# A change to a kernel

A Trainium2 kernel in raw Bass. Each change is traced through the code before it is run; then its result is given, and at the end why.

## The inputs

From the reference program:

~~~python
D_MODEL = 1024
BATCH = 1
SEQ = 256
DEPTH = 2
MEM_LEN = 256
BRANCH_WIDTH = D_MODEL // 2
N_BRANCH = 4
RWKV_HEAD_DIM = 64
RWKV_HEADS = BRANCH_WIDTH // RWKV_HEAD_DIM
RWKV_LORA = 64
RWKV_GN_EPS = 64e-5
MLA_NOPE = 64
MLA_ROPE = 32
MLA_V = 64
MLA_HEADS = BRANCH_WIDTH // MLA_V
MLA_Q_LORA = 3 * D_MODEL // 8
MLA_KV_LORA = D_MODEL // 4
ROPE_THETA = 10000.0
Q_BLOCK = 128
CONV_KERNEL = 31
XATTN_HEADS = 4
XATTN_HEAD_DIM = BRANCH_WIDTH // XATTN_HEADS
DEEPNORM_ALPHA = (2.0 * DEPTH) ** 0.25
DEEPNORM_BETA = (8.0 * DEPTH) ** -0.25
LN_EPS = 1e-5
RMS_EPS = 1e-6
MASK_VALUE = -1e30
RWKV_SHIFT_COLS = 3 * BRANCH_WIDTH + 2 * RWKV_LORA
SPLIT_SIZES = (
    RWKV_SHIFT_COLS, BRANCH_WIDTH,
    MLA_Q_LORA, MLA_KV_LORA, MLA_ROPE, BRANCH_WIDTH,
    2 * BRANCH_WIDTH, BRANCH_WIDTH,
    BRANCH_WIDTH, BRANCH_WIDTH,
    N_BRANCH * D_MODEL,
)
SPLIT_POINTS = tuple(int(s) for s in np.cumsum(SPLIT_SIZES)[:-1])
IN_COLS = int(sum(SPLIT_SIZES))
CTX_LEN = 256
def setup_inputs(seed=0):
    out = dict(first_inputs(seed))
    for name, value in second_inputs(seed + 1).items():
        if name != "x":
            out[name + "_2"] = value
    return out
def setup_inputs(seed=0):
    import zlib
    import numpy as np
    out = dict(_drawn_inputs(seed))
    spreads = {}
    factors = {'mem': 6.805,
     'b_gate': 8.0,
     'rwkv_w2': 8.0,
     'rwkv_a0': 8.0,
     'rwkv_a2': 2.935,
     'rwkv_k_k': 8.0,
     'rwkv_k_a': 8.0,
     'rwkv_lnx_g': 8.0,
     'rwkv_lnx_b': 8.0,
     'mla_q_norm': 8.0,
     'mla_w_uq': 4.362,
     'mla_kv_norm': 8.0,
     'mla_w_ukv': 3.08,
     'conv_b': 8.0,
     'conv_ln_g': 8.0,
     'conv_ln_b': 8.0,
     'xattn_w_mem_kv': 6.552,
     'b_mod_2': 2.957,
     'g_pre_2': 8.0,
     'g_post_2': 8.0,
     'na_rpb_2': 8.0,
     'swa_sink_2': 8.0}
    for name, (base, spread) in spreads.items():
        noise = np.random.default_rng([zlib.crc32(name.encode()), seed]).standard_normal(out[name].shape)
        drawn = base * np.exp(spread * noise) if base else spread * noise
        out[name] = __import__('jax').numpy.asarray(drawn.astype(out[name].dtype))
    for name, factor in factors.items():
        out[name] = (out[name] * factor).astype(out[name].dtype)
    return out
~~~

## The kernel

This version passes the check below. Parts that the changes do not touch are left out, as marked.

~~~python
import math
from contextlib import ExitStack
import numpy as np
import concourse.bass as bass
from concourse import mybir
F32 = mybir.dt.float32
F32R = mybir.dt.float32r
I32 = mybir.dt.int32
ALU = mybir.AluOpType
ACT = mybir.ActivationFunctionType
AX = mybir.AxisListType
P = 128
D = 1024
# ... lines 14 to 16 left out
DEPTH = 2
W = 512
KW = W // P
HEADS = 8
CHUNK = 64
# ... lines 22 to 36 left out
def stream_of_a_layer():
    def rows(w):
# ... lines 39 to 82 left out
    rows(6)
# ... lines 84 to 86 left out
    rows(7)
    columns_of(7)
    gate(0, 1)
    rows(8)
# ... lines 91 to 106 left out
for _name, _n in (("mu", 13), ("w0", 4), ("a0", 4), ("k_k", 4), ("k_a", 4), ("r_k", 4), ("lnx_g", 4),
                  ("lnx_b", 4), ("q_norm", 3), ("kv_norm", 2), ("conv_w", 4 * CONV_K), ("conv_b", 4),
                  ("conv_ln_g", 4), ("conv_ln_b", 4), ("b_gate", 32)):
    VEC1[_name] = _at
    _at += _n
# ... lines 112 to 119 stand in the diff
NCON = _at
def constants():
    c = np.zeros((P, NCON), np.float32)
    r = np.arange(P)[:, None]
    k = np.arange(P)[None, :]
    def put(name, a):
        c[:, CON[name]:CON[name] + a.shape[1]] = a
# ... lines 127 to 139 stand in the diff
    freq = (10000.0 ** (-np.arange(0, 32, 2, dtype=np.float32) / np.float32(32))).astype(np.float32)
    put("inv_freq", freq[np.arange(P) % 16][:, None])
    put("sum4", r % 32 == np.arange(2)[None, :])
    put("rope_sign", np.where(np.arange(P) % 32 < 16, -1.0, 1.0)[:, None])
# ... lines 144 to 157 left out
def first_model(nc, io, x_tok, mod, early, out=None):
    with ExitStack() as ctx:
        def sb(name, shape, dt=F32):
            return ctx.enter_context(nc.sbuf_tensor("m1_" + name, shape, dt))
# ... lines 162 to 183 left out
        bank = ctx.enter_context(nc.psum_tensor("m1_bank", [P, 8, 512], F32))
        def wk(at, n):
            return work[:, at * T:(at + n) * T]
        def units(at, n):
            return wk(at, n).rearrange("p (u t) -> p u t", t=T)
        def c(name, n=P):
            return con[:, CON[name]:CON[name] + n]
        def v(name, i=0, rows=slice(0, P)):
            return vec[rows, VEC1[name] + i:VEC1[name] + i + 1]
        def A(i):
            return bank[:, 2 + i, :]
        ident = c("ident")
# ... lines 196 to 198 left out
        prob = wk(0, 8)
        probT = wk(8, 8).rearrange("p (b q) -> p b q", q=P)
        qf, kf, vm = units(16, 8), units(24, 8), wk(32, 4).rearrange("p (i c) -> p i c", c=W)
# ... lines 202 to 205 left out
        kmT, vmem = units(56, 4), wk(60, 4).rearrange("p (i c) -> p i c", c=W)
# ... lines 207 to 212 left out
        AR = wk(49, 16).rearrange("p (g i s t) -> p g i s t", g=4, i=2, s=4)
        Bf, Kf = units(65, 4), units(69, 4)
        Btm = hT[:, 14:18, :].rearrange("p u t -> p (u t)").rearrange("p (i c) -> p i c", c=W)
        Ktm = hT[:, 18:22, :].rearrange("p u t -> p (u t)").rearrange("p (i c) -> p i c", c=W)
        Vtm = hT[:, 22:26, :].rearrange("p u t -> p (u t)").rearrange("p (i c) -> p i c", c=W)
        bv = hT[:, 26:30, :]
# ... lines 219 to 228 stand in the diff
        Y = hT[:, 44:48, :].rearrange("p u t -> p (u t)").rearrange("p (i c) -> p i c", c=W)
        Ysq = hT[:, 40:44, :].rearrange("p u t -> p (u t)")
        mg = hT[:, 0:8, :]
        def sgate(t):
            return hT[:, 8:12, :] if t % 2 == 0 else ext[:, 0:4, :]
        yln = hT[:, 12:20, :].rearrange("p u t -> p (u t)").rearrange("p (i c) -> p i c", c=D)
        s = {n: ctx.enter_context(nc.semaphore("m1_" + n)) for n in (
            "slot0 slot1 slot2 slot3 loaded c_in c_act mcol_ps vec_in half_in rows_in x_in out_st panel_used bank_free0 bank_free1 "
            "xT_ps xT_sb xT_split high_in split_in branches_read mem_in conv_h conv_pad conv_sg conv_acc mean_ps cen_in csq_in var_ps "
            "cstd_in cnorm conv_act conv_done lat_sq_in lat_ps lat_std lat_n_in q_ps k_ps v_ps q_sb rope_in v_sb kpe_in "
            "sc_ps sm_in exp_in p_in pt_ps pt_sb o_ps o_done ang_in trig_in mixed tanh_in wa_ps wa_in "
            "kk_in ksq_in knorm_ps knorm_in rwkv_f tm_ps tm_in rk_in bonus_ps prod_ps prod_in pow_ps0 pow_ps1 pow_dve0 pow_dve1 pow_act0 pow_act1 "
            "rv_ps rv_in mt_ps mt_in zt_ps zt_in y_ps y_in st_ps st_in ysq_in ystd_req ystd_in yn_in yt_ps yaff_in rw_done sig_in proj_ps merged "
            "wout_ps ln_var ln_std layer_done").split()}
        slot = [s["slot0"], s["slot1"], s["slot2"], s["slot3"]]
        pow_ps, pow_dve, pow_act = ([s[n + "0"], s[n + "1"]] for n in ("pow_ps", "pow_dve", "pow_act"))
        bank_free = [s["bank_free0"], s["bank_free1"]]
        dve_n, act_n = (8, 9), (6, 5)
# ... lines 247 to 249 left out
        def _(sp):
# ... lines 251 to 253 left out
            sp.dma_start(cosb[:, :].bitcast(I32), io["positions"]).then_inc(s["loaded"], 16)
            sp.dma_start(con[:, :], io["con"]).then_inc(s["loaded"], 16)
# ... lines 256 to 259 left out
            sp.dma_start(early["vec"][:, :], io["vec2"]).then_inc(early["loaded"], 16)
# ... lines 261 to 265 left out
            sp.dma_start(early["mem"][:, :].rearrange("p (i d) -> p i d", d=D), io["ctx"]).then_inc(early["loaded"], 16)
# ... lines 267 to 278 left out
        def _(pe):
            mm = nc.tensor.matmul
            def transpose(out, in_):
                return nc.tensor.transpose(out, in_, ident)
            with pe.Fori(0, DEPTH) as l:
# ... lines 284 to 353 left out
                pe.wait_ge(s["loaded"], 32)
# ... lines 355 to 474 left out
                for half, rhs in ((0, rsq[0:64, 0, :]), (1, pm[64:128, M_L, :])):
                    rows = slice(half * 64, half * 64 + 64)
# ... lines 477 to 482 left out
                pe.wait_ge(s["ksq_in"], l + 1)
                for k in range(KW):
                    last = mm(A(4 + k // 2)[:, (k % 2) * T:(k % 2 + 1) * T], c("head_ones"), rsq[:, k, :],
                              start=True, stop=True)
                last.then_inc(s["knorm_ps"], 1)
# ... lines 488 to 496 left out
                pe.wait_ge(s["rwkv_f"], l + 1)
                for n, src in enumerate((Bf, Kf, pm[:, M_V:M_V + 4, :])):
                    if n == 2:
                        pe.wait_ge(s["tm_in"], 4 * l + 1)
                    for i in range(NT):
                        for k in range(KW):
                            last = transpose(A((2 * n) % 4 + i)[:, k * P:(k + 1) * P], src[:, k, i * P:(i + 1) * P])
                    last.then_inc(s["tm_ps"], 1)
                pe.wait_ge(s["tm_in"], 4 * l + 2)
                pe.wait_ge(s["rk_in"], l + 1)
                for k in range(KW):
                    last = mm(A(4 + k // 2)[:, (k % 2) * T:(k % 2 + 1) * T], c("head_ones"), rsq[:, k, :],
                              start=True, stop=True)
                last.then_inc(s["bonus_ps"], 1)
                for par in range(2):
                    r = slice(64 * par, 64 * par + 64)
                    at = CON["ident"] + 64 * par
                    for i in range(NT):
                        for g in range(4):
# ... lines 516 to 525 stand in the diff
                    k = 2 * l + i
                    pe.wait_ge(s["st_in"], 4 * l + 2 * i + 1)
                    if i:
                        pe.wait_ge(s["y_in"], 2 * l + i)
                    for g in range(4):
# ... lines 531 to 542 stand in the diff
                        elif g == 1:
                            mod_rows(7)
                        elif g == 3 and i == 0:
                            mod_rows(6)
# ... lines 547 to 591 stand in the diff
                    else:
                        gate(0, 1)
                    pe.wait_ge(pow_act[0], k * act_n[0] + 6)
                    pe.wait_ge(pow_dve[1], k * dve_n[1] + 9)
                    chunks = range(2 if i == 0 else 1)
                    for g in range(4):
                        for ch in chunks:
                            rows = slice(64 * ch, 64 * ch + 64)
                            last = mm(A(1 + ch)[:, g * P:(g + 1) * P], UA[rows, g * P:(g + 1) * P],
                                      Btm[rows, i, g * P:(g + 1) * P], start=True, stop=True)
# ... lines 602 to 609 stand in the diff
                        for h in range(HEADS):
                            at = slice(h * 64, (h + 1) * 64)
                            out_ = A(4 + ch)[64 * (h % 2):64 * (h % 2) + 64, (h // 2) * 64:(h // 2 + 1) * 64]
                            mm(out_, Btm[rows, i, at], UV[rows, at], start=h < 2, stop=False, skip_group_check=True)
# ... lines 614 to 621 stand in the diff
                    for ch in range(2):
                        n1 = 2 * i + ch
                        rows = slice(64 * ch, 64 * ch + 64)
                        pe.wait_ge(s["st_in"], 4 * l + n1 + 1)
                        if n1 < 3:
                            for g in range(4):
                                mm(A(4 + ch)[:, g * 64:(g + 1) * 64], MT[:, ch, g, :], S[:, n1 % 2, g, :],
                                   start=False, stop=False, skip_group_check=True)
                            mm(A(4 + ch)[:, 0:T], ident, S[:, n1 % 2, :, :].rearrange("p g v -> p (g v)"),
                               start=False, stop=True, skip_group_check=True).then_inc(s["st_ps"], 1)
                        if ch == 0:
                            pe.wait_ge(s["zt_in"], k + 1)
                        for h in range(HEADS):
                            last = mm(A(3)[rows, h * 64:(h + 1) * 64], AR[:, h // 2, i, 2 + h % 2, rows], S[:, n1 % 2, h // 2, :],
                                      start=False, stop=True, skip_group_check=True)
                    last.then_inc(s["y_ps"], 1)
                    if i == 0:
                        mod_columns(6)
# ... lines 640 to 663 left out
        def _(act):
            a_ = nc.scalar.activation
            act.sem_inc(bank_free[0], 1)
            act.sem_inc(bank_free[1], 1)
# ... lines 668 to 672 left out
            with act.Fori(0, DEPTH) as l:
                def used(name):
                    act.wait_ge(s["panel_used"], l * PANELS1 + PANEL[name] + 1)
                def mod_rows(w):
                    for v in range(2 * w, 2 * w + 2):
                        used(("mod", 2 * v + 1))
                        b = USE[("row", v)][0]
                        a_(mrow[:, (v % 2) * 512:(v % 2 + 1) * 512], bank[:, b, :], ACT.Copy).then_inc(bank_free[b], 1)
                def mod_columns(w):
                    act.wait_ge(s["mcol_ps"], l * PAIRS + w + 1)
                    b = USE[("col", w)][0]
                    a_(mod[:, bass.ds(l * 144 + 16 * w, 16)], bank[:, b, 0:16], ACT.Copy).then_inc(bank_free[b], 1)
                def gate(q, p):
# ... lines 686 to 694 left out
                    if p == 1:
                        act.drain()
                        act.sem_inc(s["sig_in"], 1)
                def high(c_):
                    n = PANEL[("in", c_)]
                    act.wait_ge(slot[n % RING], (l * (PANELS1 // RING) + n // RING + 1) * 16)
                    a_(ws[:, c_ % 3, 0, :], ring[:, n % RING, :], ACT.Copy).then_inc(s["high_in"], 1)
                for n in range(2):
                    used(("mem", n))
                    a_(kmT[:, 2 * n:2 * n + 2, :], bank[:, n, :].rearrange("p (u t) -> p u t", t=T),
                       ACT.Copy).then_inc(bank_free[n], 1)
# ... lines 706 to 710 left out
                for n in range(4):
                    act.wait_ge(s["xT_ps"], 8 * l + n + 1)
                    i, q = n // 2, n % 2
                    a_(xT[:, 4 * q:4 * q + 4, i * P:(i + 1) * P],
                       A(n).rearrange("p (k t) -> p k t", t=P), ACT.Copy).then_inc(s["xT_sb"], 1)
                used(("mem", 3))
                for n in range(2):
                    a_(vmem[:, n, :], bank[:, n, :], ACT.Copy).then_inc(bank_free[n], 1)
                act.wait_ge(s["vec_in"], 32 * (l + 1))
                for n in range(24):
# ... lines 721 to 723 left out
                    a_(hT[:, 2 * n:2 * n + 2, :], bank[:, n % 2, :].rearrange("p (u t) -> p u t", t=T),
                       ACT.Copy if n < 16 else ACT.Silu).then_inc(bank_free[n % 2], 1)
# ... lines 726 to 743 left out
                for n in range(4):
                    act.wait_ge(s["xT_ps"], 8 * l + 4 + n + 1)
                    i, q = n // 2, n % 2
                    a_(xF[:, 4 * q:4 * q + 4, i * P:(i + 1) * P],
                       A(2 + n).rearrange("p (k t) -> p k t", t=P), ACT.Copy).then_inc(s["xT_sb"], 1)
# ... lines 749 to 767 left out
                for a in range(4):
# ... lines 769 to 771 left out
                    for h in range(nh):
                        src = prob[:, h * T:(h + 1) * T] if a < 2 else A(h // 2)[:, (h % 2) * T:(h % 2 + 1) * T]
# ... lines 774 to 801 left out
                act.wait_ge(s["kk_in"], l + 1)
                a_(rsq, kk, ACT.Square).then_inc(s["ksq_in"], 1)
                gate(3, 1)
                act.wait_ge(s["knorm_ps"], l + 1)
                for j in range(2):
                    last = a_(rsq[:, 2 * j:2 * j + 2, :], A(4 + j).rearrange("p (u t) -> p u t", t=T), ACT.Sqrt)
                last.then_inc(s["knorm_in"], 1)
# ... lines 809 to 815 left out
                for n, dst in enumerate((Btm, Ktm, Vtm)):
                    act.wait_ge(s["tm_ps"], 4 * l + n + 1)
                    for i in range(NT):
                        last = a_(dst[:, i, :], A((2 * n) % 4 + i), ACT.Copy)
                    last.then_inc(s["tm_in"], 1)
                act.wait_ge(s["tm_ps"], 4 * l + 4)
# ... lines 822 to 829 stand in the diff
                    if i == 0:
                        gate(7, 1)
                    else:
# ... lines 833 to 848 stand in the diff
                        mod_columns(7)
# ... lines 850 to 856 stand in the diff
                    act.wait_ge(s["y_ps"], k + 1)
                    a_(Y[:, i, :], A(3), ACT.Copy).then_inc(s["y_in"], 1)
                    if i == 0:
# ... lines 860 to 878 left out
        def _(dve):
# ... lines 880 to 885 left out
            dve.sem_inc(s["layer_done"], 1)
            dve.wait_ge(s["loaded"], 32)
# ... lines 888 to 906 left out
            dve.sem_inc(s["ang_in"], 1)
# ... lines 908 to 911 left out
            def over_heads(x, n):
                return x.unsqueeze(1).broadcast_to([x.shape[0], n, x.shape[-1]])
            with dve.Fori(0, DEPTH) as l:
# ... lines 915 to 920 left out
                def merge(q):
# ... lines 922 to 925 left out
                    for j in range(2):
                        to = mg[:, u0 + 2 * j:u0 + 2 * j + 2, :] if t < 2 else sgate(t)[:, 2 * j:2 * j + 2, :]
# ... lines 928 to 933 left out
                    dve.sem_inc(s["merged"], 1)
# ... lines 935 to 956 left out
                dve.sem_inc(s["conv_acc"], 1)
# ... lines 958 to 976 left out
                V.tensor_tensor(conv, conv, over_heads(padded[:, 1, 0:T], KW), ALU.mult).then_inc(s["cnorm"], 1)
# ... lines 978 to 984 left out
                V.tensor_copy(kf[lo, :, :], over_heads(kpe_tmp[lo, 0, :], HEADS)).then_inc(s["kpe_in"], 1)
                for n in range(2):
                    dve.wait_ge(s["q_ps"], 2 * l + n + 1)
                    for j in range(2):
                        b = A(1 + 2 * n + j)
                        hs = slice(4 * n + 2 * j, 4 * n + 2 * j + 2)
# ... lines 991 to 995 left out
                    hs = slice(4 * n, 4 * n + 4)
                    V.tensor_tensor(qf[lo, hs, :], qf[lo, hs, :], rope_tmp[lo, hs, :], ALU.add).then_inc(s["rope_in"], 1)
                dve.wait_ge(s["conv_act"], l + 1)
                V.tensor_tensor(brT[:, 8:12, :], conv, hT[:, U_GC:U_GC + 4, :], ALU.mult).then_inc(s["conv_done"], 1)
                for a in range(4):
# ... lines 1001 to 1003 left out
                    if a < 2:
# ... lines 1005 to 1009 left out
                        V.tensor_reduce(small[:, 0:8], p3, AX.X, ALU.max, negate=True).then_inc(s["sm_in"], 1)
# ... lines 1011 to 1038 left out
                last.then_inc(s["kk_in"], 1)
# ... lines 1040 to 1058 left out
                dve.wait_ge(s["knorm_in"], l + 1)
# ... lines 1060 to 1086 left out
                V.memset(Pp[:, :, :].rearrange("p g (c t) -> p g c t", t=CHUNK)[:, :, :, 0:1], 1.0)
                dve.drain()
                V.tensor_tensor(Kf, k2, Pn, ALU.mult)
                V.tensor_tensor(Pn, sa, Pn, ALU.mult)
                dve.drain()
                V.tensor_tensor(Bf, kk, Pn, ALU.mult)
                for half in range(2):
                    rows = slice(64 * half, 64 * half + 64)
                    V.scalar_tensor_tensor(AR[rows, :, :, half, :].rearrange("p g i t -> p (g i) t"),
                                           kk[rows, :, :].rearrange("p g (i t) -> p (g i) t", t=P), -1.0,
                                           Pp[rows, :, :].rearrange("p g (i t) -> p (g i) t", t=P), ALU.mult, ALU.mult)
                    V.tensor_tensor(AR[rows, :, :, 2 + half, :].rearrange("p g i t -> p (g i) t"),
                                    pm[rows, M_R:M_R + 4, :].rearrange("p g (i t) -> p (g i) t", t=P),
                                    Pi[rows, :, :].rearrange("p g (i t) -> p (g i) t", t=P), ALU.mult)
                Pend = small[:, 96:112].rearrange("p (g c) -> p g c", g=4)
                V.tensor_copy(Pend, Pi[:, :, :].rearrange("p g (c t) -> p g c t", t=CHUNK)[:, :, :, CHUNK - 1])
                V.memset(S[:, 0, :, :], 0.0)
                dve.drain()
                dve.sem_inc(s["rwkv_f"], 1)
# ... lines 1106 to 1108 left out
                dve.sem_inc(s["rk_in"], 1)
                merge(6)
                dve.wait_ge(s["bonus_ps"], l + 1)
                for j in range(2):
                    V.tensor_tensor(bv[:, 2 * j:2 * j + 2, :], A(4 + j).rearrange("p (u t) -> p u t", t=T),
                                    pm[:, M_V + 2 * j:M_V + 2 * j + 2, :], ALU.mult)
                dve.drain()
                dve.wait_ge(s["tm_in"], 4 * l + 3)
# ... lines 1117 to 1154 stand in the diff
                    if i == 0:
                        merge(7)
                    dve.wait_ge(s["mt_ps"], k + 1)
                    for ch in range(2 if i == 0 else 1):
                        last = V.tensor_tensor(MT[:, ch, :, :], four(A(1 + ch)), over_heads(c("head_ones"), 4), ALU.mult)
                    last.then_inc(s["mt_in"], 1)
                    dve.wait_ge(s["zt_ps"], k + 1)
                    for par in range(2):
                        rows = slice(64 * par, 64 * par + 64)
                        last = V.tensor_tensor(AR[rows, :, i, 2 + par, :], four(A(0)[rows, :]), AR[rows, :, i, 2 + par, :], ALU.add)
                    last.then_inc(s["zt_in"], 1)
                    for ch in range(2):
                        n1 = 2 * i + ch
                        if n1 < 3:
                            dve.wait_ge(s["st_ps"], 3 * l + n1 + 1)
                            V.tensor_tensor(S[:, (n1 + 1) % 2, :, :], A(4 + ch)[:, 0:T].rearrange("p (g v) -> p g v", g=4),
                                            Pend[:, :, n1:n1 + 1].broadcast_to([P, 4, 64]), ALU.mult).then_inc(s["st_in"], 1)
                dve.wait_ge(s["y_in"], 2 * l + 2)
                Y3 = Y[:, :, :].rearrange("p i (h c) -> p (i h) c", c=64)
                V.tensor_reduce(small[:, 32:48], Y3, AX.X, ALU.add)
# ... lines 1175 to 1177 left out
                V.tensor_tensor(Y3, Y3, small[:, 32:48].unsqueeze(2).broadcast_to([P, 16, 64]), ALU.subtract).then_inc(s["ystd_req"], 1)
                dve.wait_ge(s["ysq_in"], l + 1)
                V.tensor_reduce(small[:, 32:48], Ysq.rearrange("p (h c) -> p h c", c=64), AX.X, ALU.add).then_inc(s["ystd_req"], 1)
# ... lines 1181 to 1184 left out
                V.tensor_tensor(Y3, Y3, small[:, 48:64].unsqueeze(2).broadcast_to([P, 16, 64]), ALU.mult).then_inc(s["yn_in"], 1)
# ... lines 1186 to 1190 left out
                dve.sem_inc(s["rw_done"], 1)
# ... lines 1192 to 1210 left out
                dve.sem_inc(s["ln_var"], 1)
# ... lines 1212 to 1227 left out
                dve.sem_inc(s["layer_done"], 1)
                dve.sem_inc(s["x_in"], 1)
# ... lines 1230 to 1240 left out
def layout_first(inp):
# ... lines 1242 to 1244 left out
    rows = np.zeros((DEPTH, 2 * D), np.float32)
    splits = np.cumsum([1664, 512, 384, 256, 32, 512, 1024, 512, 512, 512])
    for l in range(DEPTH):
# ... lines 1248 to 1250 left out
        put = panels[l * PANELS1:(l + 1) * PANELS1]
# ... lines 1252 to 1287 left out
        rows[l] = np.concatenate([inp["ln_g"][l], inp["ln_b"][l]])
# ... lines 1289 to 1301 left out
HS = 4
HD = 64
PANELS2 = 80
AT_W1A, AT_W2A, AT_IN, AT_V, AT_OUT, AT_W1B, AT_W2B = 0, 22, 33, 41, 43, 47, 69
F_AQ, F_BQ, F_BQS, F_FU, F_BKS, F_AK, F_BK = 0, 3, 6, 9, 11, 12, 15
CON2 = {}
_at = 0
for _name, _n in (("ident", 128), ("ones", 128), ("cos", 256), ("sin", 256), ("dft_d", 256), ("dft_c", 512),
                  ("dft_s", 512), ("window", 512), ("columns", 512)):
# ... lines 1311 to 1315 left out
def constants_second():
    c = np.zeros((P, NCON2), np.float32)
    def put(name, a):
        c[:, CON2[name]:CON2[name] + a.shape[1]] = a
# ... lines 1320 to 1329 left out
    same = (p[:, None] // HD == p[None, :] // HD)
# ... lines 1331 to 1334 left out
    both = lambda a: a.reshape(NT, P, T).transpose(1, 0, 2).reshape(P, NT * T)
# ... lines 1336 to 1342 left out
def second_model(nc, io, x_tok, mod, early, out):
    with ExitStack() as ctx:
        def sb(name, shape, dt=F32):
            return ctx.enter_context(nc.sbuf_tensor("m2_" + name, shape, dt))
# ... lines 1347 to 1354 left out
        rows = sb("rows", [P, 2, D])
        bias = sb("bias", [P, NT, 6, T])
        aT_low = sb("aT_low", [P, KD, T2], F32R)
        with ExitStack() as attention:
            prob = attention.enter_context(nc.sbuf_tensor("m2_prob", [P, 3, 2 * T2], F32))
        hs = sb("hs", [P, HS, 2, T2], F32R)
# ... lines 1361 to 1365 left out
        bank = ctx.enter_context(nc.psum_tensor("m2_bank", [P, 8, 512], F32))
# ... lines 1367 to 1373 left out
        def c(name, n=P, at=0):
            return con[:, CON2[name] + at:CON2[name] + at + n]
        def tok(i):
            return x_tok[:, i, :] if i < NT else ctx_tok[:, i - NT, :]
        ident = early["con"][:, CON["ident"]:CON["ident"] + P]
# ... lines 1379 to 1396 left out
        def _(sp):
# ... lines 1398 to 1413 left out
            sp.dma_start(con[:, :], io["con2"]).then_inc(s["tables"], 16)
# ... lines 1415 to 1504 left out
        def _(pe):
# ... lines 1506 to 1640 left out
            pe.wait_ge(early["loaded"], 32)
            e = f = item = 0
            for l in range(DEPTH):
# ... lines 1644 to 1668 left out
                def angles():
                    pe.wait_ge(s["f_free"], 8 * l + 8)
                    pe.wait_ge(s["tables"], 16)
# ... lines 1672 to 1684 left out
                def scores(n):
                    _, i, g = ITEMS[n]
                    q0, k0, step = (F_AQ, F_AK, 1) if g < 3 else (F_BQ, F_BK, 0)
# ... lines 1688 to 1769 left out
        def _(act):
# ... lines 1771 to 1787 left out
            def scaled(e, i):
                act.wait_ge(s["rn_in"], IN_TILES[e] + i + 1)
                a_(y[:, i, :], tok(i), ACT.Copy, scale=small[:, 4 + i:5 + i]).then_inc(s["xn_in"], 1)
            def high(e, st, j0):
# ... lines 1792 to 1800 left out
                for j in (j0 + 1, j0):
                    if j == j0:
                        act.wait_ge(s["op_in"], 2 * base + j0 // 2 + 1)
                    a_(aT[:, 2 * j:2 * j + 2, st * T:(st + 1) * T], bank[:, 4 * st + j, :].rearrange("p (k t) -> p k t", t=T),
                       ACT.Copy).then_inc(s["aT_in"], 1)
# ... lines 1806 to 1841 left out
            def feed_forward(l, sub, e, f, tiles):
# ... lines 1843 to 1847 left out
                def high_hidden(u, g):
                    a_(hs[:, u % HS, 0, 0:tiles * P], hidT[:, bass.ds(g * 2 + u, 1), 0:tiles * P]
                       .rearrange("p o t -> p (o t)"), ACT.Copy).then_inc(s["hs_in"], 1)
# ... lines 1851 to 1875 left out
            for l in range(DEPTH):
# ... lines 1877 to 1891 left out
                def value_rows(i):
# ... lines 1893 to 1896 left out
                    a_(v_tok[:, i, :], bank[:, 4 + i, :], ACT.Copy).then_inc(s["v_in"], 1)
# ... lines 1898 to 1914 left out
                def copy_transposes(n):
                    nk = 4 if ITEMS[n][1] < NT else 2
                    act.wait_ge(s["pt_ps"], n + 1)
                    a_(probT[:, n % 2, :, :].rearrange("p (h b) q -> p h b q", h=2)[:, :, 0:nk, :],
                       bank[:, 4:6, 0:nk * P].rearrange("p h (b q) -> p h b q", q=P), ACT.Copy).then_inc(s["pt_sb"], 1)
                def high_out(n):
                    _, i, g = ITEMS[n]
                    act.wait_ge(s["o_ps"], n + 1)
                    a_(aT[:, g, i * P:(i + 1) * P], bank[:, 6 + n % 2, 0:P], ACT.Copy).then_inc(s["o_high"], 1)
# ... lines 1924 to 1947 left out
        def _(dve):
# ... lines 1949 to 1951 left out
            dve.sem_inc(s["h_free"], 2)
            V.memset(eps, 1e-6)
            nsink = small[:, 104:104 + 6 * DEPTH]
            dve.wait_ge(early["loaded"], 32)
# ... lines 1956 to 1968 left out
            dve.sem_inc(s["mods_in"], 1)
# ... lines 1970 to 1980 left out
            def residual(e, i):
                halves = lambda x: x.rearrange("p (h c) -> p h c", h=2)
# ... lines 1983 to 1989 left out
                V.tensor_tensor(halves(tok(i)), halves(tok(i)), out, ALU.add).then_inc(s["x_new"], 1)
            def normed(e, i):
                dve.wait_ge(s["sd_in"], IN_TILES[e] + i + 1)
                inverse(small[:, 4 + i:5 + i], small[:, i:i + 1])
                dve.sem_inc(s["rn_in"], 1)
# ... lines 1995 to 2077 left out
            for l in range(DEPTH):
# ... lines 2079 to 2082 left out
                dve.wait_ge(s["tables"], 16)
                dve.wait_ge(s["bias_dma"], 16 * 24 * (l + 1))
                for i in range(NT):
                    V.tensor_tensor(bias[:, i, :, :], bias[:, i, :, :], bc(c("columns", T, i * T), 6), ALU.add)
# ... lines 2087 to 2155 left out
def layout_second(inp):
# ... lines 2157 to 2159 left out
    for l in range(DEPTH):
        put = panels[l * PANELS2:(l + 1) * PANELS2]
# ... lines 2162 to 2185 left out
def program(nc, io, out):
    with ExitStack() as ctx:
        x_tok = ctx.enter_context(nc.sbuf_tensor("x_tok", [P, NT, D], F32))
        mod = ctx.enter_context(nc.sbuf_tensor("mod", [P, DEPTH * 9 * KD * 2], F32))
        early = {"vec": ctx.enter_context(nc.sbuf_tensor("m2_vec", [P, NVEC2], F32)),
                 "con": ctx.enter_context(nc.sbuf_tensor("m1_con", [P, NCON], F32)),
                 "mem": ctx.enter_context(nc.sbuf_tensor("memT_ctx", [P, NT * D], F32)),
                 "loaded": ctx.enter_context(nc.semaphore("m2_loaded"))}
        first_model(nc, io, x_tok, mod, early)
        second_model(nc, io, x_tok, mod, early, out)
def kernel(**inputs):
    import concourse.bacc as bacc
    from concourse.bass_utils import run_bass_kernel_spmd
    inputs = {name: np.asarray(a) for name, a in inputs.items()}
# ... lines 2200 to 2208 left out
~~~

## The check

Each version is built for the chip and then run in the instruction-level simulator with its race detector on. The run must end, and the outputs must be finite and agree with the reference within bounds. A version can fail by a data race, a semaphore race, a deadlock, NaN or inf, wrong values, a read of memory that it has not written, or a refusal by the build. The simulator fills memory that was never written with NaN and refuses most reads of bytes that still belong to an earlier tile.

## Change 1, to the kernel above

~~~diff
--- before.py
+++ after.py
@@ -112,8 +112,8 @@
 NVEC1 = _at
 CON = {}
 _at = 0
-for _name, _n in (("ident", 128), ("ones", 128), ("head_ones", 128), ("diag16_T", 128), ("lower_T", 128),
-                  ("lower_incl_T", 128), ("diag16", 128), ("off16", 128), ("off32", 128), ("scan", 64),
+for _name, _n in (("ident", 128), ("ones", 128), ("head_ones", 128), ("diag16_T", 64), ("lower_T", 64),
+                  ("lower_incl_T", 64), ("diag16", 64), ("off16", 64), ("off32", 64), ("ident64", 64), ("scan", 64),
                   ("causal", 512), ("inv_freq", 1), ("rope_sign", 1), ("sum4", 2)):
     CON[_name] = _at
     _at += _n
@@ -127,13 +127,14 @@
     put("ident", r == k)
     put("ones", np.ones((P, P)))
     put("head_ones", r // 64 == k // 64)
-    same = r // CHUNK == k // CHUNK
-    put("lower_T", same & (k > r))
-    put("lower_incl_T", same & (k >= r))
-    put("diag16", (r // 16 == k // 16) & (r > k))
-    put("diag16_T", (r // 16 == k // 16) & (k > r))
-    put("off16", (r // 32 == k // 32) & (r // 16 > k // 16))
-    put("off32", same & (r // 32 > k // 32))
+    r64, k64 = r % CHUNK, np.arange(CHUNK)[None, :]
+    put("lower_T", k64 > r64)
+    put("lower_incl_T", k64 >= r64)
+    put("diag16", (r64 // 16 == k64 // 16) & (r64 > k64))
+    put("diag16_T", (r64 // 16 == k64 // 16) & (k64 > r64))
+    put("off16", (r64 // 32 == k64 // 32) & (r64 // 16 > k64 // 16))
+    put("off32", r64 // 32 > k64 // 32)
+    put("ident64", r64 == k64)
     put("scan", np.broadcast_to(np.arange(CHUNK)[None, :] != 0, (P, CHUNK)))
     keys = np.arange(T)[None, :]
     put("causal", np.concatenate([np.where(keys <= r + P * i, 0.0, -1e30) for i in range(NT)], axis=1))
@@ -219,10 +220,10 @@
         S = hT[:, 30:32, :].rearrange("p n (g v) -> p n g v", g=4)
         X = hT[:, 36:44, :].rearrange("p u t -> p (u t)").rearrange("p (i h s c) -> p i h s c", i=NT, h=HEADS, s=2)
         def mat(at):
-            return wk(at, 4).rearrange("p (h t) -> p h t", h=HEADS)
+            return wk(at, 2).rearrange("p (h t) -> p h t", h=HEADS)
         ND, E1, E2, NTD, MKT, QbT, QkT, U, Tr, N2, NT2, G = (mat(4 * i) for i in range(12))
         def mats(at, n, step=1):
-            return wk(at * 4, (n - 1) * step * 4 + 4).rearrange("p (m h t) -> p m h t", h=HEADS, t=P)[:, ::step, :, :]
+            return wk(at * 4, (n - 1) * step * 4 + 4).rearrange("p (m x h t) -> p m x h t", x=2, h=HEADS, t=CHUNK)[:, ::step, 0, :, :]
         UX = wk(32, 4).rearrange("p (s h c) -> p s h c", s=2, h=HEADS)
         UA, UV = wk(32, 2), wk(34, 2)
         MT = wk(36, 4).rearrange("p (c g k) -> p c g k", c=2, g=4)
@@ -516,10 +517,14 @@
                             last = nc.tensor.transpose(A(2 + par)[:, (4 * i + g) * 64:(4 * i + g + 1) * 64],
                                                        AR[r, g, i, par, :], con[r, at:at + 64])
                 last.then_inc(s["tm_ps"], 1)
+                halves = (slice(0, CHUNK), slice(CHUNK, P))
+                def tables():
+                    pe.wait_ge(s["loaded"], 32)
                 def heads4(q, lhsT, rhs, b):
                     for h in range(4 * q, 4 * q + 4):
-                        last = mm(A(b)[:, (h % 4) * P:(h % 4 + 1) * P], lhsT[:, h, :], rhs[:, h, :],
-                                  start=True, stop=True)
+                        for r in halves:
+                            last = mm(A(b)[r, (h % 4) * CHUNK:(h % 4 + 1) * CHUNK], lhsT[r, h, :], rhs[r, h, :],
+                                      start=True, stop=True)
                     return last
                 pe.wait_ge(s["tm_in"], 4 * l + 4)
                 for i in range(NT):
@@ -531,12 +536,14 @@
                         if g >= 2:
                             pe.wait_ge(s["prod_in"], k * 4 + g - 1)
                         b = 3 * (g % 2)
-                        rhs = AR[:, g, i, :, :].rearrange("p s t -> p (s t)")
-                        mm(A(b), Bf[:, g, i * P:(i + 1) * P], rhs, start=True, stop=True)
-                        mm(A(b + 1), Kf[:, g, i * P:(i + 1) * P], rhs, start=True, stop=True)
+                        for x, src in ((0, Bf), (1, Kf)):
+                            for r in halves:
+                                mm(A(b + x)[r, 0:4 * CHUNK].rearrange("p (s t) -> p s t", s=4),
+                                   src[:, g, i * P + r.start:i * P + r.stop], AR[:, g, i, :, r], start=True, stop=True)
                         for par in range(2):
-                            last = mm(A(b + 2)[:, par * P:(par + 1) * P], AR[:, g, i, par, :],
-                                      Bf[:, g, i * P:(i + 1) * P], start=True, stop=True)
+                            for r in halves:
+                                last = mm(A(b + 2)[r, par * CHUNK:(par + 1) * CHUNK], AR[:, g, i, par, r],
+                                          Bf[:, g, i * P + r.start:i * P + r.stop], start=True, stop=True)
                         last.then_inc(s["prod_ps"], 1)
                         if g == 1 and i == 0:
                             gate(7, 1)
@@ -547,45 +554,57 @@
                         elif g == 3:
                             mod_columns(7)
                     pe.wait_ge(s["prod_in"], k * 4 + 4)
+                    tables()
                     for q in range(2):
                         heads4(q, NTD, ND, 3 * q)
                         heads4(q, ND, NTD, 3 * q + 1).then_inc(pow_ps[q], 1)
                     for h in range(HEADS):
-                        last = mm(A(5)[:, h * 64:(h + 1) * 64], MKT[:, h, :], Vtm[:, i, h * 64:(h + 1) * 64],
-                                  start=True, stop=True)
+                        for r in halves:
+                            last = mm(A(5)[r, h * 64:(h + 1) * 64], MKT[r, h, :], Vtm[r, i, h * 64:(h + 1) * 64],
+                                      start=True, stop=True)
                     last.then_inc(s["rv_ps"], 1)
                     for q in range(2):
                         pe.wait_ge(pow_dve[q], k * dve_n[q] + 1)
                         pe.wait_ge(pow_act[q], k * act_n[q] + 1)
                         if q:
                             pe.wait_ge(s["rv_in"], k + 1)
+                        tables()
                         heads4(q, N2, U, 3 * q + 2)
                         heads4(q, NT2, N2, 3 * q)
                         heads4(q, N2, NT2, 3 * q + 1).then_inc(pow_ps[q], 1)
                     for q in range(2):
                         pe.wait_ge(pow_dve[q], k * dve_n[q] + 2)
                         pe.wait_ge(pow_act[q], k * act_n[q] + 2)
+                        tables()
                         heads4(q, ND, U, 3 * q + 2)
                         heads4(q, NTD, ND, 3 * q).then_inc(pow_ps[q], 1)
                     for q in range(2):
                         pe.wait_ge(pow_dve[q], k * dve_n[q] + 3)
                         pe.wait_ge(pow_act[q], k * act_n[q] + 3)
+                        tables()
                         heads4(q, N2, U, 3 * q + 2).then_inc(pow_ps[q], 1)
                     for level, E in enumerate((E1, E2)):
                         for q in range(2):
                             pe.wait_ge(pow_dve[q], k * dve_n[q] + 4 + 2 * level)
+                            tables()
+                            heads4(q, E, U, 3 * q + 1)
                             for h in range(4 * q, 4 * q + 4):
-                                transpose(A(3 * q)[:, (h % 4) * P:(h % 4 + 1) * P], U[:, h, :])
-                            heads4(q, E, U, 3 * q + 1).then_inc(pow_ps[q], 1)
+                                for r in halves:
+                                    last = mm(A(3 * q)[r, (h % 4) * CHUNK:(h % 4 + 1) * CHUNK], U[r, h, :], c("ident64", CHUNK)[r, :],
+                                              start=True, stop=True)
+                            last.then_inc(pow_ps[q], 1)
                         for q in range(2):
                             pe.wait_ge(pow_dve[q], k * dve_n[q] + 5 + 2 * level)
                             pe.wait_ge(pow_act[q], k * act_n[q] + 4 + level)
+                            tables()
                             heads4(q, Tr, G, 3 * q + 2).then_inc(pow_ps[q], 1)
                     for q in range(2):
                         pe.wait_ge(pow_dve[q], k * dve_n[q] + 8)
+                        tables()
                         for h in range(4 * q, 4 * q + 4):
-                            last = mm(A(3 * q)[:, (h % 4) * P:(h % 4 + 1) * P], U[:, h, :],
-                                      X[:, i, h, :, :].rearrange("p s c -> p (s c)"), start=True, stop=True)
+                            for r in halves:
+                                last = mm(A(3 * q)[r, (h % 4) * P:(h % 4 + 1) * P], U[r, h, :],
+                                          X[r, i, h, :, :].rearrange("p s c -> p (s c)"), start=True, stop=True)
                         last.then_inc(pow_ps[q], 1)
                     if i == 0:
                         branch(7)
@@ -602,8 +621,9 @@
                     last.then_inc(s["mt_ps"], 1)
                     for h in range(HEADS):
                         at = slice(h * 64, (h + 1) * 64)
-                        last = mm(A(0)[64 * (h % 2):64 * (h % 2) + 64, (h // 2) * P:(h // 2 + 1) * P], UA[:, at], QbT[:, h, :],
-                                  start=True, stop=True)
+                        for r in halves:
+                            last = mm(A(0)[64 * (h % 2):64 * (h % 2) + 64, (h // 2) * P + r.start:(h // 2) * P + r.stop],
+                                      UA[r, at], QbT[r, h, :], start=True, stop=True)
                     last.then_inc(s["zt_ps"], 1)
                     for ch in chunks:
                         rows = slice(64 * ch, 64 * ch + 64)
@@ -614,8 +634,9 @@
                             mm(out_, Ktm[rows, i, at], Vtm[rows, i, at], start=False, stop=False, skip_group_check=True)
                     for h in range(HEADS):
                         at = slice(h * 64, (h + 1) * 64)
-                        mm(A(3)[:, at], QkT[:, h, :], Vtm[:, i, at], start=h == 0, stop=False, skip_group_check=True)
-                        mm(A(3)[:, at], QbT[:, h, :], UV[:, at], start=False, stop=False, skip_group_check=True)
+                        for r in halves:
+                            mm(A(3)[r, at], QkT[r, h, :], Vtm[r, i, at], start=h == 0, stop=False, skip_group_check=True)
+                            mm(A(3)[r, at], QbT[r, h, :], UV[r, at], start=False, stop=False, skip_group_check=True)
                     if i == 0:
                         gate(0, 0)
                     pe.wait_ge(s["mt_in"], k + 1)
@@ -822,8 +843,8 @@
                 for par in range(2):
                     last = a_(X[:, :, par::2, 0, :], A(2 + par).rearrange("p (i g c) -> p i g c", i=NT, g=4), ACT.Copy)
                 last.then_inc(s["tm_in"], 1)
-                def four(x):
-                    return x.rearrange("p (h t) -> p h t", t=P)
+                def blocks4(x):
+                    return x[:, 0:4 * CHUNK].rearrange("p (h t) -> p h t", t=CHUNK)
                 for i in range(NT):
                     k = 2 * l + i
                     hs = [slice(4 * q, 4 * q + 4) for q in range(2)]
@@ -833,16 +854,16 @@
                         mod_rows(7)
                     for q in range(2):
                         act.wait_ge(pow_ps[q], k * 9 + 1)
-                        a_(NT2[:, hs[q], :], four(A(3 * q + 1)), ACT.Copy).then_inc(pow_act[q], 1)
+                        a_(NT2[:, hs[q], :], blocks4(A(3 * q + 1)), ACT.Copy).then_inc(pow_act[q], 1)
                     act.wait_ge(s["rv_ps"], k + 1)
                     a_(X[:, i, :, 1, :], A(5).rearrange("p (h c) -> p h c", c=64), ACT.Copy).then_inc(s["rv_in"], 1)
                     for q in range(2):
                         act.wait_ge(pow_ps[q], k * 9 + 2)
-                        a_(mats(0, 2, 3)[:, :, hs[q], :], bank[:, 2 + 3 * q:4 + 3 * q, :].rearrange("p b (h t) -> p b h t", t=P),
+                        a_(mats(0, 2, 3)[:, :, hs[q], :], bank[:, 2 + 3 * q:4 + 3 * q, 0:4 * CHUNK].rearrange("p b (h t) -> p b h t", t=CHUNK),
                            ACT.Copy).then_inc(pow_act[q], 1)
                     for q in range(2):
                         act.wait_ge(pow_ps[q], k * 9 + 3)
-                        a_(N2[:, hs[q], :], four(A(3 * q)), ACT.Copy).then_inc(pow_act[q], 1)
+                        a_(N2[:, hs[q], :], blocks4(A(3 * q)), ACT.Copy).then_inc(pow_act[q], 1)
                     if i == 0:
                         mod_rows(6)
                     else:
@@ -850,7 +871,7 @@
                     for level in range(2):
                         for q in range(2):
                             act.wait_ge(pow_ps[q], k * 9 + 5 + 2 * level)
-                            a_(Tr[:, hs[q], :], four(A(3 * q)), ACT.Copy).then_inc(pow_act[q], 1)
+                            a_(Tr[:, hs[q], :], blocks4(A(3 * q)), ACT.Copy).then_inc(pow_act[q], 1)
                     act.wait_ge(pow_ps[0], k * 9 + 9)
                     a_(UX[:, :, 0:4, :], A(0).rearrange("p (h s c) -> p s h c", h=4, s=2), ACT.Copy).then_inc(pow_act[0], 1)
                     gate(0, i)
@@ -1117,38 +1138,40 @@
                 dve.sem_inc(s["st_in"], 1)
                 def four(x):
                     return x.rearrange("p (h t) -> p h t", t=P)
+                def blocks4(x):
+                    return x[:, 0:4 * CHUNK].rearrange("p (h t) -> p h t", t=CHUNK)
                 for i in range(NT):
                     for g in range(4):
                         dve.wait_ge(s["prod_ps"], (2 * l + i) * 4 + g + 1)
                         b = 3 * (g % 2)
                         hs = slice(2 * g, 2 * g + 2)
                         def masked(at, n, src, m):
-                            V.tensor_tensor(mats(at, n)[:, :, hs, :], src.broadcast_to([P, n, 2, P]),
-                                            c(m[0], len(m) * P).rearrange("p (m t) -> p m t", t=P).unsqueeze(2).broadcast_to([P, n, 2, P]),
-                                            ALU.mult)
-                        pair = bank[:, 2 + b:4 + b, :].rearrange("p b (s h t) -> p b s h t", s=2, h=2)
+                            V.tensor_tensor(mats(at, n)[:, :, hs, :], src.broadcast_to([P, n, 2, CHUNK]),
+                                            c(m[0], len(m) * CHUNK).rearrange("p (m t) -> p m t", t=CHUNK).unsqueeze(2)
+                                            .broadcast_to([P, n, 2, CHUNK]), ALU.mult)
+                        pair = bank[:, 2 + b:4 + b, 0:4 * CHUNK].rearrange("p b (s h t) -> p b s h t", s=2, h=2)
                         masked(3, 2, pair[:, :, 0, :, :], ("diag16_T", "lower_T"))
                         masked(5, 2, pair[:, :, 1, :, :], ("lower_incl_T",))
-                        masked(0, 3, A(b + 2)[:, 0:256].rearrange("p (m h t) -> p m h t", m=1, h=2), ("diag16", "off16", "off32"))
+                        masked(0, 3, A(b + 2)[:, 0:2 * CHUNK].rearrange("p (m h t) -> p m h t", m=1, h=2), ("diag16", "off16", "off32"))
                         dve.drain()
-                        V.tensor_tensor(U[:, hs, :], NTD[:, hs, :], over_heads(ident, 2), ALU.add).then_inc(s["prod_in"], 1)
+                        V.tensor_tensor(U[:, hs, :], NTD[:, hs, :], over_heads(c("ident64", CHUNK), 2), ALU.add).then_inc(s["prod_in"], 1)
                     k = 2 * l + i
                     hs = [slice(4 * q, 4 * q + 4) for q in range(2)]
                     def add_u(step):
                         for q in range(2):
                             dve.wait_ge(pow_ps[q], k * 9 + step)
-                            V.tensor_tensor(U[:, hs[q], :], four(A(3 * q + 2)), U[:, hs[q], :], ALU.add)\
+                            V.tensor_tensor(U[:, hs[q], :], blocks4(A(3 * q + 2)), U[:, hs[q], :], ALU.add)\
                                 .then_inc(pow_dve[q], 1)
                     for q in range(2):
                         dve.wait_ge(pow_ps[q], k * 9 + 1)
-                        V.tensor_copy(N2[:, hs[q], :], four(A(3 * q))).then_inc(pow_dve[q], 1)
+                        V.tensor_copy(N2[:, hs[q], :], blocks4(A(3 * q))).then_inc(pow_dve[q], 1)
                     add_u(2)
                     add_u(3)
                     add_u(4)
                     for level in range(2):
                         for q in range(2):
                             dve.wait_ge(pow_ps[q], k * 9 + 5 + 2 * level)
-                            V.tensor_copy(G[:, hs[q], :], four(A(3 * q + 1))).then_inc(pow_dve[q], 1)
+                            V.tensor_copy(G[:, hs[q], :], blocks4(A(3 * q + 1))).then_inc(pow_dve[q], 1)
                         add_u(6 + 2 * level)
                     dve.wait_ge(pow_ps[1], k * 9 + 9)
                     V.tensor_copy(UX[:, :, 4:8, :], A(3).rearrange("p (h s c) -> p s h c", h=4, s=2)).then_inc(pow_dve[1], 1)
~~~

### Trace

1. The hunks in order.
 - CON: `diag16_T` to `off32` shrink from 128 to 64 columns, and `ident64` (64) is added between `off32` and `scan`.
 - `constants`: masks are built from `r % CHUNK` against 64 columns.
 - `mat` and `mats`: a matrix takes 8 x 64 columns of its four units; the stride stays four units.
 - PE: `halves` and `tables()` are added, and `heads4` issues two 64x64 matmuls per head.
 - PE products: each is split by output half.
 - PE chain: `tables()` before each group; halves in `rv`, the transposes and the `X` product; the `E` product now precedes the transposes.
 - PE `zt` into A(0) and `QkT`/`QbT` into A(3): split by halves.
 - ACT and DVE: `four` becomes `blocks4` over bank columns 0:256.

2. Table offsets. `masked(3, 2, ..., ("diag16_T", "lower_T"))` reads 2 x 64 columns from `diag16_T`; `lower_T` is next. `("diag16", "off16", "off32")` reads 192 columns, and the three are consecutive. `("lower_incl_T",)` reads 64 and broadcasts to n = 2. The total falls by 6 x 64 and rises by 64, so 320 fewer columns. For partition 70, `r64` is 6; `k64 > 6` is what the old `same & (k > r)` gave within columns 64..127. The masks agree.

3. Matrix storage. `wk(at, 2)` is 512 columns, so h = 8 by t = 64. `mats(3, 2)` takes 8 units, split m = 2, x = 2, h = 8, t = 64; `0` on x selects the first two units of slots 3 and 4, which are `NTD` and `MKT`. `mats(0, 2, 3)` takes 16 units, m = 4, `::3` giving slots 0 and 3, `ND` and `NTD`. Both match `mat(4 * i)`. Does any matmul read the unwritten half? `lhsT[r, h, :]` has only t = 64, so no.

4. Products, g = 0, i = 0, r = 64:128. `src[:, 0, 64:128]` is K = 128, M = 64; `AR[:, 0, 0, :, r]` is [128, 4, 64]; the output is A(0)[64:128, 0:256]. DVE reads `bank[:, 2+b:4+b, 0:4*CHUNK]` as s = 2, h = 2, t = 64, which is s of `AR` split in two. The third product fills A(2)[:, 0:128], read as h = 2, t = 64. Both halves use all rows, so they are one row tile. At i = 1, g = 3 the base is bank A(3) and source columns are 128..255, inside T = 256. These agree.

5. Arithmetic of the chain. A block-diagonal product equals the product of its 64x64 blocks, so lhsT and rhs on the same half, with output on that half, is right. The transpose is `U[r, h, :]` against `ident64[r]`, giving `U` transposed in the same half. `X[r, i, h, :, :]` is 128 columns, output `(h % 4) * P`, and the UX copies still read `(h s c)`. `U` starts as `NTD` plus `ident64`, after `dve.drain()`. Values are right if every matmul lands.

6. Counts and reuse of banks. Increments per q per i on `pow_ps`: 1 + 1 + 1 + 1 + 4 + 1 = 9, matching `k * 9`. Moving `heads4(q, E, U, 3*q+1)` before the transposes leaves a single increment, now on the last transpose. Is the `E` result finished by then? The Trainium skill's TensorE page states that matmuls complete in program order, so DVE reading A(3q+1) at step 5 is covered. A(3q+1) was last read by ACT at pow_act 2, or by DVE copying `G` at level 0, both waited for earlier by PE.

7. `tables()` waits for `loaded` at 32. Two DMAs of 16 raise it, and the PE loop already has `pe.wait_ge(s["loaded"], 32)` before this region. Nothing printed lowers it, so the added waits always pass. They add no ordering against another PE matmul.

8. A(3) accumulation. `start=h == 0` is issued for r = 0:64 and then for r = 64:128. Does the second start erase the first half's bits? The PSUM page gives the zero region as the bank times the quadrants written, so the second clears quadrants 2 and 3 only. `QbT` at h = 0, r = 0 has already added in quadrants 0 and 1. For h = 1 the bits in new columns are clear, so `QkT` overwrites and `QbT` adds. This closes.

9. Row tiles. `lhsT[r, h, :]` with r = 0:64 is a matmul on rows 0..63; with r = 64:128 on rows 64..127. In `heads4` the outputs go to partitions 0..63 and 64..127 of one bank. Can the two run at once and collide? The PSUM page quotes AWS that different row tiles may not access the same bank at the same time, while its measurement names the bank times quadrant. Quadrants 0-1 against 2-3 are distinct, so the measured form is not met here; the quoted form is.

10. `zt`, h = 0: `A(0)[64 * (h % 2):64 * (h % 2) + 64, ...]` is partitions 0..63 for both values of r. r = 0:64 writes columns 0..63 from `UA[0:64]`; r = 64:128 writes columns 64..127 from `UA[64:128]`. So row tiles 0 and 64, both in column tile 0, write one bank and the same two quadrants in adjacent instructions. h = 1 repeats this on quadrants 2 and 3, up to h = 7. What separates them? Nothing is printed between the two `mm` calls but the loop; the only increment is `zt_ps` after h = 7. Before the change one K = 128 matmul per head did this, so there was one row tile.

11. Is queue order enough? The TensorE page says matmuls of distinct row groups run concurrently, starting about 4 ns apart, and complete in order. Completion order therefore does not keep the writes apart. The PSUM page reports two writes from different row tiles of one tiling mode into one bank times quadrant as `PSUM_COLLISION`, with wrong sums at one or two columns. Here each matmul writes 64 columns, so the streams overlap. Disjoint columns do not help, as the guard is by bank and quadrant.

12. The neighbouring state products keep one row tile per bank: `A(4 + ch)` is written from `Btm[rows]`, rows by ch, and `A(1 + ch)` from `UA[rows]` likewise. The split A(3) matmuls resemble `heads4`: two row tiles, distinct quadrants.

13. Weighing. Layouts, masks, counts, accumulation bits and bank reuse all close, so wrong values, NaN and deadlock are not indicated. The one open fault is two row tiles in one bank, first in `heads4` under the strict wording and, under the measured wording as well, in `zt`. The remaining doubt is whether the check flags two writes of the same engine issued in order; if it does not, the results agree with the reference. The forecast is a PSUM bank conflict between row tiles, held with moderate confidence.

Verdict before the run: it fails with a data race (chance of passing: 46 in 100).

### Result

The version failed with a data race.

~~~text
PsumBankConflict: PSUM bank conflict (core 0): PE WRITE(m1_bank) and the earlier PE WRITE(m1_bank) both use PSUM bank 2, partitions 0-31, and nothing orders them: the earlier instruction is PE instruction #2210 and engine PE is only synchronized with PE instructions through #2185. PSUM collision: two Tensor Engine matmuls from different row tiles (stationary operands at SBUF partitions 0 and 64, tiling mode 64x64) write the same PSUM bank quadrant (partitions 0-63 and 0-63) without ordering. The PE array runs different row tiles of one tiling mode concurrently; on trn2 this is NRT error 1004 (PSUM_COLLISION) at 4 or more fp32 columns per matmul and silently wrong sums at 1-2 columns.
Prior Instruction I-3012 :  PE Matmult out=[dt.float32@m1_bank_set+1024:[[4096, 64], [1, 64]]] in=[dt.float32@m1_work_set+5120:[[18688, 64], [1, 64]], dt.float32@m1_work_set+8192:[[18688, 64], [1, 64]]] start_tensor_calc=True stop_tensor_calc=True tile_size=(64, 64) tile_position=(0, 0) 
Current Instruction I-3013 :  PE Matmult out=[dt.float32@m1_bank_set+1088:[[4096, 64], [1, 64]]] in=[dt.float32@m1_work_set+1201152:[[18688, 64], [1, 64]], dt.float32@m1_work_set+1204224:[[18688, 64], [1, 64]]] start_tensor_calc=True stop_tensor_calc=True tile_size=(64, 64) tile_position=(64, 0) 
~~~

## Trying a fix

Step 10 found it. PSUM bank 2 is A(0): outputs +1024 and +1088 are its columns 0 and 64, partitions 0-63. Inputs +5120 and +8192 are `QbT` and `UA`; I-3012 and I-3013 are h = 0's two row tiles. A completion wait must separate the tiles.

~~~diff
--- before.py
+++ after.py
@@ -620,10 +620,12 @@
                                       Btm[rows, i, g * P:(g + 1) * P], start=True, stop=True)
                     last.then_inc(s["mt_ps"], 1)
-                    for h in range(HEADS):
-                        at = slice(h * 64, (h + 1) * 64)
-                        for r in halves:
+                    for n, r in enumerate(halves):
+                        if n:
+                            pe.wait_ge(s["zt_ps"], 2 * k + 1)
+                        for h in range(HEADS):
+                            at = slice(h * 64, (h + 1) * 64)
                             last = mm(A(0)[64 * (h % 2):64 * (h % 2) + 64, (h // 2) * P + r.start:(h // 2) * P + r.stop],
                                       UA[r, at], QbT[r, h, :], start=True, stop=True)
-                    last.then_inc(s["zt_ps"], 1)
+                        last.then_inc(s["zt_ps"], 1)
                     for ch in chunks:
                         rows = slice(64 * ch, 64 * ch + 64)
@@ -1182,5 +1184,5 @@
                         last = V.tensor_tensor(MT[:, ch, :, :], four(A(1 + ch)), over_heads(c("head_ones"), 4), ALU.mult)
                     last.then_inc(s["mt_in"], 1)
-                    dve.wait_ge(s["zt_ps"], k + 1)
+                    dve.wait_ge(s["zt_ps"], 2 * k + 2)
                     for par in range(2):
                         rows = slice(64 * par, 64 * par + 64)
~~~

All eight matmuls of row tile 0 now finish before one of row tile 64 starts, so no two row tiles of `zt` meet in A(0). `zt_ps` rises twice per k, and the DVE wait becomes 2 * k + 2 to match; a left-out user of that count would break. The split A(3) products and `heads4` keep each row tile on its own quadrants. A fault hidden behind this one remains possible, but the printed counts and banks close, so a pass is likely. Chance of passing: 87 in 100.

The patched version passed the check.

The run confirms that the `zt_ps` wait between the halves satisfies the check and that the count of 2 * k + 2 on DVE fits; the patched version was not run on a chip. The patch cures the fault, since the second row tile starts only after the first has completed. It gives up the overlap of the two row tiles in `zt`; the 64x64 split stays. `heads4` and the split A(3) products were left as they were.

## Why change 1 failed

The deciding rule is stated by the message and by the Trainium skill's page on PSUM: two TensorE writes from different row tiles of one tiling mode into one bank and quadrant, with nothing to order them, can run at once and collide, even at disjoint columns. Before the change one K = 128 matmul per head wrote all the `zt` columns, so a single row tile reached each quadrant of A(0). A chip would be harmed too: at 64 columns the page gives error 1004.

The trace in hindsight. Steps 10 and 11 decided it and hold. The result settles step 13's doubt whether the check flags two writes of one engine: it does.

Step 9's doubt, `heads4` with two row tiles in one bank but distinct quadrants, is settled for the checker: the patched version keeps `heads4` as it was and passes. The AWS wording quoted in step 9 forbids the pattern, while the PSUM page's measured collision names the same quadrant. The split A(3) matmuls of step 12 also remain in the patched version.

To carry over. When a K = 128 matmul is split into row halves, check for each pair of halves whether the output quadrants differ as well; if both halves write the same quadrants of one PSUM bank, disjoint columns and queue order do not keep the row tiles apart. A wait for the first tile's completion does, and so does a separate bank for each row tile.
